# Start-up of the decoder layer: PE warm-up, input and vector loads, and the block sizes of the first gate linear

A Trainium2 kernel in Tile, reviewed for correctness before it was run.

## The reference

~~~python
import math
import jax, jax.numpy as jnp
from jax import lax
import numpy as np
D_MODEL = 2048
BATCH = 1
SEQ = 256
DEPTH = 1
N_META = 16
BLOCK_Q = 128
ATT_HEAD_DIM = 64
ATT_V_DIM = 2 * ATT_HEAD_DIM
ATT_WIDTH = D_MODEL // 2
N_ATT_HEADS = ATT_WIDTH // ATT_V_DIM
CONV_WIDTH = D_MODEL // 2
CONV_K = 3
N_BRANCH = 2
QK_WIDTH = N_ATT_HEADS * 2 * ATT_HEAD_DIM
IN_WIDTH = 3 * QK_WIDTH + 3 * CONV_WIDTH
D_FF = ((8 * D_MODEL // 3 + 255) // 256) * 256
RMS_EPS = 1e-6
NEG_INF = -1e30
kernel_name = "hybrid_diffattn_shortconv_macaron"
def rms_norm(x, g):
    xf = x.astype(jnp.float32)
    y = xf * lax.rsqrt(jnp.mean(xf * xf, axis=-1, keepdims=True) + RMS_EPS)
    return (y * g.astype(jnp.float32)).astype(x.dtype)
def swiglu_ffn(h, w_gu, w_down):
    gate, up = jnp.split(h @ w_gu, 2, axis=-1)
    return (jax.nn.silu(gate) * up) @ w_down
def lambda_init_for_layer(layer_idx):
    return 0.8 - 0.6 * math.exp(-0.3 * (layer_idx - 1))
def short_conv_mixer(b_gate, c_gate, u, conv_w):
    v = c_gate * u
    L = v.shape[1]
    vp = jnp.pad(v, ((0, 0), (CONV_K - 1, 0), (0, 0)))
    y = conv_w[0] * vp[:, 0:L]
    for tap in range(1, CONV_K):
        y = y + conv_w[tap] * vp[:, tap:tap + L]
    return b_gate * y
def diff_attention(q, k, v, lam, subln_g, lambda_init):
    Bsz, L = q.shape[0], q.shape[1]
    pf = (BLOCK_Q - N_META % BLOCK_Q) % BLOCK_Q
    pb = (-(L + pf)) % BLOCK_Q
    Lp = L + pf + pb
    nb = Lp // BLOCK_Q
    qp = jnp.pad(q, ((0, 0), (pf, pb), (0, 0), (0, 0), (0, 0)))
    kp = jnp.pad(k, ((0, 0), (pf, pb), (0, 0), (0, 0), (0, 0)))
    vp = jnp.pad(v, ((0, 0), (pf, pb), (0, 0), (0, 0)))
    key_pos = jnp.arange(Lp)
    key_valid = (key_pos >= pf) & (key_pos < pf + L)
    scale = ATT_HEAD_DIM ** -0.5
    qb = qp.reshape(Bsz, nb, BLOCK_Q, N_ATT_HEADS, 2, ATT_HEAD_DIM).transpose(1, 0, 2, 3, 4, 5)
    def one_block(args):
        blk, q_blk = args
        q_pos = blk * BLOCK_Q + jnp.arange(BLOCK_Q)
        s = jnp.einsum('bqhcd,bkhcd->bchqk', q_blk, kp,
                       preferred_element_type=jnp.float32) * scale
        mask = (key_pos[None, :] <= q_pos[:, None]) & key_valid[None, :]
        s = jnp.where(mask, s, NEG_INF)
        p = jax.nn.softmax(s, axis=-1)
        a = p[:, 0] - lam * p[:, 1]
        return jnp.einsum('bhqk,bkhv->bqhv', a.astype(vp.dtype), vp)
    out = lax.map(one_block, (jnp.arange(nb), qb))
    out = out.transpose(1, 0, 2, 3, 4).reshape(Bsz, Lp, N_ATT_HEADS, ATT_V_DIM)[:, pf:pf + L]
    out = rms_norm(out, subln_g) * (1.0 - lambda_init)
    return out.reshape(Bsz, L, ATT_WIDTH)
def setup_inputs(seed: int = 0) -> dict:
    key = jax.random.key(seed)
    ks = jax.random.split(key, 24)
    D, F = D_MODEL, D_FF
    def nrm(k, shape, scale):
        return jax.random.normal(k, shape, jnp.float32) * scale
    def gain(k, shape):
        return 1.0 + 0.02 * jax.random.normal(k, shape, jnp.float32)
    return {
        "x": nrm(ks[0], (BATCH, SEQ, D), 1.0),
        "meta_tokens": nrm(ks[1], (N_META, D), 1.0),
        "norm_ffn1": gain(ks[2], (DEPTH, D)),
        "ffn1_w_gu": nrm(ks[3], (DEPTH, D, 2 * F), D ** -0.5),
        "ffn1_w_down": nrm(ks[4], (DEPTH, F, D), F ** -0.5),
        "norm_mix": gain(ks[5], (DEPTH, D)),
        "w_in": nrm(ks[6], (DEPTH, D, IN_WIDTH), D ** -0.5),
        "conv_w": nrm(ks[7], (DEPTH, CONV_K, CONV_WIDTH), CONV_K ** -0.5),
        "lambda_q1": nrm(ks[8], (DEPTH, ATT_HEAD_DIM), 0.1),
        "lambda_k1": nrm(ks[9], (DEPTH, ATT_HEAD_DIM), 0.1),
        "lambda_q2": nrm(ks[10], (DEPTH, ATT_HEAD_DIM), 0.1),
        "lambda_k2": nrm(ks[11], (DEPTH, ATT_HEAD_DIM), 0.1),
        "subln": gain(ks[12], (DEPTH, ATT_V_DIM)),
        "w_branch": nrm(ks[13], (DEPTH, N_BRANCH, ATT_WIDTH, D), ATT_WIDTH ** -0.5),
        "w_gate": nrm(ks[14], (DEPTH, D, N_BRANCH * D), D ** -0.5),
        "w_out": nrm(ks[15], (DEPTH, D, D), D ** -0.5),
        "norm_ffn2": gain(ks[16], (DEPTH, D)),
        "ffn2_w_gu": nrm(ks[17], (DEPTH, D, 2 * F), D ** -0.5),
        "ffn2_w_down": nrm(ks[18], (DEPTH, F, D), F ** -0.5),
        "norm_final": gain(ks[19], (D,)),
    }
def reference(x, meta_tokens, norm_ffn1, ffn1_w_gu, ffn1_w_down, norm_mix, w_in, conv_w,
              lambda_q1, lambda_k1, lambda_q2, lambda_k2, subln, w_branch, w_gate, w_out,
              norm_ffn2, ffn2_w_gu, ffn2_w_down, norm_final):
    Bsz = x.shape[0]
    meta = jnp.broadcast_to(meta_tokens.astype(x.dtype)[None], (Bsz, N_META, D_MODEL))
    s = jnp.concatenate([meta, x], axis=1)
    L = s.shape[1]
    splits = [QK_WIDTH, 2 * QK_WIDTH, 3 * QK_WIDTH,
              3 * QK_WIDTH + CONV_WIDTH, 3 * QK_WIDTH + 2 * CONV_WIDTH]
    for layer in range(DEPTH):
        lam_init = lambda_init_for_layer(layer + 1)
        h = rms_norm(s, norm_ffn1[layer])
        s = s + 0.5 * swiglu_ffn(h, ffn1_w_gu[layer], ffn1_w_down[layer])
        h = rms_norm(s, norm_mix[layer])
        q, k, v, b_gate, c_gate, u = jnp.split(h @ w_in[layer], splits, axis=-1)
        q = q.reshape(Bsz, L, N_ATT_HEADS, 2, ATT_HEAD_DIM)
        k = k.reshape(Bsz, L, N_ATT_HEADS, 2, ATT_HEAD_DIM)
        v = v.reshape(Bsz, L, N_ATT_HEADS, ATT_V_DIM)
        lam = (jnp.exp(jnp.sum(lambda_q1[layer].astype(jnp.float32) * lambda_k1[layer].astype(jnp.float32)))
               - jnp.exp(jnp.sum(lambda_q2[layer].astype(jnp.float32) * lambda_k2[layer].astype(jnp.float32)))
               + lam_init)
        y_att = diff_attention(q, k, v, lam, subln[layer], lam_init)
        y_conv = short_conv_mixer(b_gate, c_gate, u, conv_w[layer])
        ys = jnp.stack([y_att, y_conv], axis=2)
        z = jnp.einsum('blnw,nwd->blnd', ys, w_branch[layer])
        gates = jax.nn.sigmoid(h @ w_gate[layer]).reshape(Bsz, L, N_BRANCH, D_MODEL)
        merged = jnp.sum(gates * z, axis=2)
        s = s + merged @ w_out[layer]
        h = rms_norm(s, norm_ffn2[layer])
        s = s + 0.5 * swiglu_ffn(h, ffn2_w_gu[layer], ffn2_w_down[layer])
    s = rms_norm(s, norm_final)
    return s[:, N_META:]
_drawn_inputs = setup_inputs
def setup_inputs(seed=0):
    import zlib
    import numpy as np
    out = dict(_drawn_inputs(seed))
    spreads = {}
    factors = {'norm_ffn1': 5.104,
     'norm_mix': 2.727,
     'lambda_k1': 8.0,
     'lambda_q2': 8.0,
     'subln': 8.0,
     'norm_ffn2': 8.0,
     'norm_final': 2.911}
    for name, (base, spread) in spreads.items():
        noise = np.random.default_rng([zlib.crc32(name.encode()), seed]).standard_normal(out[name].shape)
        drawn = base * np.exp(spread * noise) if base else spread * noise
        out[name] = __import__('jax').numpy.asarray(drawn.astype(out[name].dtype))
    for name, factor in factors.items():
        out[name] = (out[name] * factor).astype(out[name].dtype)
    return out
~~~

## The kernel before

This version passed the check below.

Parts that the change does not touch are left out, as marked.

~~~python
import math
from contextlib import ExitStack
import concourse.bass as bass
import concourse.tile as tile
from concourse import mybir
from concourse._compat import with_exitstack
from concourse.masks import make_identity
F32 = mybir.dt.float32
F32R = mybir.dt.float32r
AF = mybir.ActivationFunctionType
ALU = mybir.AluOpType
AX = mybir.AxisListType
P = 128
D = 2048
SEQ = 256
NMETA = 16
T = SEQ + NMETA
F = 5632
DC = D // P
GC = 4
GW = GC * P
W2 = D // 2
NH = 8
HD = 64
EPS = 1e-6
NEG = -1e30
LAM_INIT = 0.8 - 0.6 * math.exp(-0.3 * 0)
KB = 2
W_BUFS = 3
ST_BUFS = 4
LB = 2
N_ACT = 24
N_AUX = 3
EVICT_AT = 1
WARM = 6
WARM_PREP = 5
HOLD = 6
LATER_AT = (4, 6)
GATES = ("DDDSDSDS", 2, {(2, 1): 3, (4, 1): 5, (6, 1): 7}, ())
FFN2_FIRST = ("DDDDSSDS", 1, {(3, 0): 4, (3, 1): 5, (6, 0): 7}, (4, 5))
FFN2 = ("DDSDSSDS", 1, {(1, 1): 2, (3, 0): 4, (3, 1): 5, (6, 0): 7}, (2, 4, 5))
AHEAD = 2
@with_exitstack
def decoder_layer(ctx: ExitStack, tc: tile.TileContext, t, out):
    nc = tc.nc
    const = ctx.enter_context(tc.tile_pool(name="const", bufs=1))
    wpool = ctx.enter_context(tc.tile_pool(name="w", bufs=W_BUFS))
    apool = ctx.enter_context(tc.tile_pool(name="a", bufs=N_ACT))
    aux = ctx.enter_context(tc.tile_pool(name="aux", bufs=N_AUX))
    tmp = ctx.enter_context(tc.tile_pool(name="tmp", bufs=2))
    psum = ctx.enter_context(tc.tile_pool(name="ps", bufs=8, space=bass.MemoryType.PSUM))
    def bank(name):
        return psum.tile([P, 512], F32, tag="acc", name=name)
    def wide(shape, name):
        return tmp.tile(shape, F32, tag="wide", bufs=4, name=name)
    ident = const.tile([P, P], F32, name="ident")
    make_identity(nc, ident)
    warm = bank("warm")
    def keep_warm(n):
        for _ in range(n):
            nc.tensor.matmul(warm[:, :P], ident, ident, start=True, stop=True)
    keep_warm(WARM)
    grow = const.tile([DC, P], F32, name="grow")
    nc.scalar.dma_start(out=grow, in_=t["norm_ffn1"][0].rearrange("(c p) -> c p", p=P))
    x = t["x"][0]
    xm = apool.tile([P, 2 * P], F32, tag="act", name="xm")
    xin = [[apool.tile([P, W2], F32, tag="act", name=f"xin{q}{i}") for i in range(2)] for q in range(2)]
    def load_x(k):
        q, cs = k // 2, slice(k % 2 * GW, (k % 2 + 1) * GW)
        for i in range(2):
            nc.sync.dma_start(out=xin[q][i][:, cs], in_=x[i * P : (i + 1) * P, k * GW : (k + 1) * GW])
    load_x(0)
    nc.scalar.dma_start(out=xm, in_=t["meta_tokens"].rearrange("t (g f) -> (t g) f", f=2 * P))
    NV = 2 * DC + 3 * NH + 1
    vrows = const.tile([NV, P], F32, name="vrows")
    G_MIX, G_FFN2, G_CONV, G_SUB = 0, DC, 2 * DC, NV - 1
    def load_gain(g0, src):
        nc.gpsimd.dma_start(out=vrows[g0 : g0 + DC, :], in_=src.rearrange("(c p) -> c p", p=P))
    load_gain(G_MIX, t["norm_mix"][0])
    load_gain(G_FFN2, t["norm_ffn2"][0])
    nc.gpsimd.dma_start(
        out=vrows[G_CONV:G_SUB, :], in_=t["conv_w"][0].rearrange("k (c p) -> (k c) p", p=P)
    )
    nc.gpsimd.dma_start(out=vrows[G_SUB:NV, :], in_=t["subln"])
    lamv = const.tile([P, 4, HD], F32, name="lamv")
    for i, n in enumerate(("lambda_q1", "lambda_k1", "lambda_q2", "lambda_k2")):
        nc.gpsimd.dma_start(out=lamv[:, i, :], in_=t[n][0:1, :].to_broadcast([P, HD]))
    ones = const.tile([P, P], F32, name="ones")
    nc.vector.memset(ones, 1.0)
    mask = const.tile([P, T], F32, name="mask")
    nc.vector.memset(mask, 0.0)
    nc.gpsimd.affine_select(
        out=mask[:, T - P :],
        in_=mask[:, T - P :],
        compare_op=ALU.is_ge,
        fill=NEG,
        base=0,
        pattern=[[-1, P]],
        channel_multiplier=1,
    )
    gp = bank("gp")
    nc.tensor.transpose(gp[:, :DC], grow, ident[:DC, :DC])
    gain1 = const.tile([P, DC], F32, name="gain1")
    nc.vector.tensor_copy(gain1, gp[:, :DC])
    vec = const.tile([P, NV], F32, name="vec")
    def col(i):
        return vec[:, i : i + 1]
    lam = const.tile([P, 1], F32, name="lam")
    subg = const.tile([P, 1], F32, name="subg")
    def make_vec():
        vp = bank("vp")
        nc.tensor.transpose(vp[:, :NV], vrows, ident[:NV, :NV])
        nc.vector.tensor_copy(vec, vp[:, :NV])
    def make_lam():
        lprod = tmp.tile([P, 2, HD], F32, tag="lprod", bufs=1, name="lprod")
        nc.vector.tensor_mul(lprod, lamv[:, 0:4:2, :], lamv[:, 1:4:2, :])
        ldot = const.tile([P, 2], F32, name="ldot")
        nc.vector.tensor_reduce(out=ldot, in_=lprod, axis=AX.X, op=ALU.add)
        lexp = const.tile([P, 2], F32, name="lexp")
        nc.scalar.activation(lexp, ldot, AF.Exp)
        nc.vector.tensor_sub(lam, lexp[:, 0:1], lexp[:, 1:2])
        nc.vector.tensor_scalar_add(lam, lam, LAM_INIT)
        nc.vector.tensor_scalar_mul(subg, col(G_SUB), 1.0 - LAM_INIT)
    sF = [apool.tile([P, GC, T], F32, tag="act", name=f"s{g}") for g in range(DC // GC)]
    def s(c, t0, t1=T):
        return sF[c // GC][:, c % GC, t0:t1]
    class Act:
        def __init__(self, name, chunks, width):
            self.width = width
            self.tiles = [
                apool.tile([P, 2, 2, width], F32R, tag="act", name=f"{name}{g}") for g in range(chunks // 2)
# ... lines 132 to 134 left out
        def part(self, c, lo, t0, t1):
            return self.tiles[c // 2][:, c % 2, lo, t0:t1]
    def split(act, g, src):
        for k in range(2):
            tl, f = act.tiles[2 * g + k], src[:, 2 * k : 2 * k + 2, :]
            nc.scalar.copy(out=tl[:, :, 0, :], in_=f)
            nc.vector.tensor_sub(tl[:, :, 1, :], f, tl[:, :, 0, :].bitcast(F32))
    def gain_split(h, c, gain):
# ... lines 143 to 147 left out
        )
        return a.ins, b.ins
    class Norm:
        def __init__(self, n0, name):
            self.n0, self.name, self.ssq = n0, name, None
        def add(self, c):
            first = self.ssq is None
            if first:
                self.ssq = tmp.tile([P, T], F32, tag="ssq", bufs=1, name="ssq")
            sq = self.ssq if first else tmp.tile([P, T], F32, tag="sq", name="sq")
            nc.scalar.activation(sq[:, self.n0 :], s(c, self.n0), AF.Square)
            if not first:
                self.last = nc.vector.tensor_add(self.ssq[:, self.n0 :], self.ssq[:, self.n0 :], sq[:, self.n0 :])
        def end(self):
            n0 = self.n0
            ps = bank("ssq_ps")
            nc.tensor.matmul(ps[:, n0:T], ones, self.ssq[:, n0:], start=True, stop=True)
            ms = tmp.tile([P, T], F32, tag="ms", bufs=1, name="ms")
            nc.vector.tensor_scalar(ms[:, n0:], ps[:, n0:T], 1.0 / D, EPS, op0=ALU.mult, op1=ALU.add)
            self.rstd = tmp.tile([P, T], F32, tag="rstd", bufs=1, name="rstd")
            rsqrt(self.rstd[:, n0:], ms[:, n0:], [P, T - n0], self.name)
        def end_tok(self):
            ms = const.tile([P, 2], F32, name="tms" + self.name)
            for i in range(2):
                ps = bank("ssq_ps")
                nc.tensor.matmul(
                    ps[:, :1], self.ssq[:, NMETA + i * P : NMETA + (i + 1) * P], ones[:, 0:1], start=True, stop=True
                )
                nc.vector.tensor_scalar(ms[:, i : i + 1], ps[:, :1], 1.0 / D, EPS, op0=ALU.mult, op1=ALU.add)
            self.rtok = const.tile([P, 2], F32, name="rtok" + self.name)
            rsqrt(self.rtok, ms, [P, 2], "t" + self.name)
    def rsqrt(out_, ms, shape, name):
        a = tmp.tile([P, T], F32, tag="rsa", bufs=1, name="rsa" + name)[:, : shape[1]]
        nc.scalar.activation(a, ms, AF.Sqrt)
        nc.vector.reciprocal(out_, a)
        nc.vector.tensor_mul(a, out_, out_)
        nc.vector.tensor_mul(a, a, ms)
        nc.vector.tensor_scalar(a, a, -0.5, 1.5, op0=ALU.mult, op1=ALU.add)
        nc.vector.tensor_mul(out_, out_, a)
    pending = []
    side = []
    later = []
    ahead = []
    def step(use, ring=True):
        ahead.append((use, ring))
        while sum(r for _, r in ahead) > AHEAD:
            ahead.pop(0)[0]()
    def drain():
        while ahead:
            ahead.pop(0)[0]()
    def linear(act, chunks, w, k0, c0, t0, t1, name, evict, before=None, side_at=(5, 9, 13), after=None):
        n = t1 - t0
        kb = KB
        nl = kb if before is not None else LB * kb
        acc = [bank(f"{name}_{j}") for j in range(GC)]
        ready = {}
        for b in range(0, len(chunks), kb):
            blk = chunks[b : b + kb]
            r0 = (k0 + blk[0]) * P
            wh = wpool.tile([P, kb, GW], F32R, tag="wh", name="wh")
            wl = wpool.tile([P, kb, GW], F32R, tag="wl", name="wl")
            m = len(blk)
            if b % nl == 0:
                st = wpool.tile([P, LB * kb, GW], F32, tag="st", bufs=ST_BUFS, name="st")
                ml = min(nl, len(chunks) - b)
                nc.sync.dma_start(
                    out=st[:, :ml, :],
                    in_=w[r0 : r0 + ml * P, c0 : c0 + GW].rearrange("(c p) f -> p c f", p=P),
                )
            sw = st[:, b % nl : b % nl + m, :]
            with ExitStack() as order:
                if before is not None:
                    for ins in ready.pop(b) if b else before(blk):
                        order.enter_context(tc.issue_after(ins))
                nc.scalar.copy(out=wh[:, :m, :], in_=sw)
                nc.vector.tensor_sub(wl[:, :m, :], sw, wh[:, :m, :].bitcast(F32))
            if before is not None and b + kb < len(chunks):
                ready[b + kb] = before(chunks[b + kb : b + 2 * kb])
            drain()
            for i, c in enumerate(blk):
                first, last = b + i == 0, b + i == len(chunks) - 1
                for j in range(GC):
                    a, f = acc[j][:, :n], slice(j * P, (j + 1) * P)
                    if 2 * n <= 512:
                        nc.tensor.matmul(acc[j][:, : 2 * n], wh[:, i, f], act.both(c, t0, t1), start=first, stop=False)
                    else:
                        nc.tensor.matmul(a, wh[:, i, f], act.part(c, 0, t0, t1), start=first, stop=False)
                        nc.tensor.matmul(a, wh[:, i, f], act.part(c, 1, t0, t1), start=False, stop=False)
                    nc.tensor.matmul(a, wl[:, i, f], act.part(c, 0, t0, t1), start=False, stop=last)
                if b + i == EVICT_AT:
                    flush()
                if b + i in LATER_AT and later:
                    later.pop(0)()
                if b + i in side_at and side:
                    side.pop(0)()
                if after is not None:
                    after(b + i)
        flush()
        pending.append(lambda: evict(acc))
    def total(ps, n):
        if 2 * n > 512:
            return ps[:, :n]
        b = tmp.tile([P, SEQ], F32, tag="half", name="half")
# ... lines 251 to 256 left out
    def linear_tok(ops, chunks, k0, name, evict, side_at=(5, 9, 13), hold=0, after=None):
        (_, _, w0, c0), (_, _, w1, c1) = ops
        nk = len(chunks)
        acc, held = [], []
        def products(b, i, q, wh, wl):
            ps, act = acc[i][q], ops[q][0]
            c, first, last = chunks[b], b == 0, b == nk - 1
            t0 = ops[q][1] + i * P
            hi, lo = act.part(c, 0, t0, t0 + P), act.part(c, 1, t0, t0 + P)
            nc.tensor.matmul(ps, hi, wh[:, q, :], start=first, stop=False)
            nc.tensor.matmul(ps, lo, wh[:, q, :], start=False, stop=False)
            nc.tensor.matmul(ps, hi, wl[:, q, :], start=False, stop=last)
        def use(b, wh, wl):
            if b == 0:
                acc.extend([bank(f"{name}{i}{q}") for q in range(2)] for i in range(2))
            for i in range(2):
                if i and b >= nk - hold:
                    held.append((b, wh, wl))
                    continue
                for q in range(2):
                    products(b, i, q, wh, wl)
            if after is not None:
                after(b)
            if b == EVICT_AT:
                flush()
            if b in LATER_AT and later:
                later.pop(0)()
            if b in side_at and side:
                side.pop(0)()
            if b < nk - 1:
                return
            flush()
            if not hold:
                pending.append(lambda: evict(acc))
                return
            for q in range(2):
# ... lines 293 to 297 left out
        for b, c in enumerate(chunks):
            if b % 2 == 0:
                st = wpool.tile([P, 2, 2, GW], F32, tag="st", bufs=ST_BUFS, name="st")
                r0 = (k0 + c) * P
                rows = [w[r0 : r0 + 2 * P, :].rearrange("(c p) f -> p c f", p=P) for w in (w0, w1)]
                if w1 is w0 and c1 == c0 + GW:
                    nc.sync.dma_start(out=st.rearrange("p c q f -> p c (q f)"), in_=rows[0][:, :, c0 : c0 + 2 * GW])
                else:
                    for q, cq in enumerate((c0, c1)):
                        nc.sync.dma_start(out=st[:, :, q, :], in_=rows[q][:, :, cq : cq + GW])
            wh, wl = parts(st[:, b % 2], held=b >= nk - hold)
            step(lambda b=b, wh=wh, wl=wl: use(b, wh, wl))
    part_last = []
    def parts(src, n=2, held=False):
        wh, wl = (
            tmp.tile([P, 1, GW], F32R, tag="sc", name=nm) if n == 1
            else (apool.tile([P, 2, GW], F32R, tag="act", name=nm) if held else wpool.tile([P, 2, GW], F32R, tag=nm, name=nm))
            for nm in ("wh", "wl")
        )
        wh, wl = wh[:, :n, :], wl[:, :n, :]
        with ExitStack() as order:
            if n == 1 and part_last:
                for ins in part_last:
                    order.enter_context(tc.issue_after(ins))
            part_last[:] = [nc.scalar.copy(out=wh, in_=src).ins]
            part_last.append(nc.vector.tensor_sub(wl, src, wh.bitcast(F32)).ins)
        return wh, wl
    ng = F // GW
    halves = [list(range(0, (ng + 1) // 2)), list(range((ng + 1) // 2, ng))]
    def gate_up(h, half, w_gu, norm, n0, before=None):
        n = T - n0
        m = Act("m", len(half) * GC, n)
        for gi, g in enumerate(half):
            sg = wide([P, GC, T], "sg")
            def gate(pg, sg=sg):
                rstd = norm.rstd[:, n0:]
                for j in range(GC):
                    gt = tmp.tile([P, T], F32, tag="gt", name="gt")
# ... lines 336 to 338 left out
            def up(pu, sg=sg, gi=gi):
                for j in range(GC):
                    nc.vector.tensor_mul(sg[:, j, :n], total(pu[j], n), sg[:, j, :n])
                split(m, gi, sg[:, :, :n])
            linear(h, list(range(DC)), w_gu, 0, g * GW, 0, n, "pg", gate, before=before)
            before = None
            linear(h, list(range(DC)), w_gu, 0, F + g * GW, 0, n, "pu", up)
        return m
    class Mixed:
        def __init__(self, act, g0, in_aux):
            self.act, self.g0, self.in_aux, self.sums = act, g0, in_aux, {}
        def renorm(self, p, norm, kind):
            f = tmp.tile([P, 2, SEQ], F32, tag="sc", name="hnf")
            for k in range(2):
                c = 2 * p + k
                nc.vector.scalar_tensor_tensor(
                    out=f[:, k, :], in0=s(c, NMETA), scalar=col(self.g0 + c), in1=norm.rstd[:, NMETA:],
                    op0=ALU.mult, op1=ALU.mult,
                )
            tl = apool.tile([P, 2, 2, SEQ], F32R, tag="act", name=f"hn{p}")
            self.act.tiles.append(tl)
            nc.scalar.copy(out=tl[:, :, 0, :], in_=f)
            nc.vector.tensor_sub(tl[:, :, 1, :], f, tl[:, :, 0, :].bitcast(F32))
            if kind == "S":
                self.combine(p, f)
        def sum(self, p):
            f = tmp.tile([P, 2, SEQ], F32, tag="sc", name="sf")
            for k in range(2):
                c = 2 * p + k
                nc.vector.tensor_scalar_mul(f[:, k, :], s(c, NMETA), col(self.g0 + c))
            self.combine(p, f)
        def combine(self, p, f):
            a11, a12, a21, a22 = (f[:, c, i * P : (i + 1) * P] for i in range(2) for c in range(2))
            q = tmp.tile([P, 4, P], F32, tag="sc", name="sums")
# ... lines 373 to 376 left out
            sp = (aux if self.in_aux else apool).tile([P, 4, 2, P], F32R, tag="act", name=f"sp{p}")
# ... lines 378 to 382 left out
    def linear_mix(plan, a, w, cols, name, done):
# ... lines 384 to 387 left out
        def product(k, left_op, wh, wl):
            first = k not in ps
            if first:
                ps[k] = bank(name + k)
            left[k] -= 1
            hi, lo = left_op
            nc.tensor.matmul(ps[k], hi, wh, start=first, stop=False)
            nc.tensor.matmul(ps[k], lo, wh, start=False, stop=False)
            nc.tensor.matmul(ps[k], hi, wl, start=False, stop=left[k] == 0)
            if left[k] == 0:
                done(k, ps[k])
        def use(p, n, products):
            for k, left_op, wh, wl in products:
                product(k, left_op, wh, wl)
            if p == turn_at and later:
                later.pop(0)()
            if n == (1 if kinds[p] == "D" else 3):
                if p == 0:
                    flush()
                if side:
                    side.pop(0)()
        def load(p):
            st = wpool.tile([P, 2, 2, GW], F32, tag="st", bufs=ST_BUFS, name="st")
            rows = w[2 * p * P : (2 * p + 2) * P, :].rearrange("(c p) f -> p c f", p=P)
            for q in range(2):
                nc.sync.dma_start(out=st[:, :, q, :], in_=rows[:, :, cols[q] : cols[q] + GW])
            if kinds[p] == "S":
                if not by_load:
                    t13s[p] = wpool.tile([P, 2, GW], F32, tag="tt", bufs=2, name="t13")
                elif p not in by_load:
                    t13s[p] = aux.tile([P, 2, GW], F32, tag="act", name="t13")
                t24s[p] = wpool.tile([P, 2, GW], F32, tag="tt", bufs=2, name="t24")
            return st
        def sums(k):
            st, t13, t24 = loaded[k], t13s[k], t24s[k]
            if k not in by_load:
                nc.vector.tensor_add(t13, st[:, 0, :, :], st.rearrange("p c q f -> p q c f")[:, 1, :, :])
            nc.vector.tensor_add(t24[:, 0, :], t13[:, 0, :], st[:, 1, 1, :])
            nc.vector.tensor_add(t24[:, 1, :], t24[:, 0, :], st[:, 1, 0, :])
        t13s, t24s = {}, {}
        def prefetch(p):
            t13 = t13s[p] = aux.tile([P, 2, GW], F32, tag="act", name="t13")
            rows = w[2 * p * P : (2 * p + 2) * P, :].rearrange("(c p) (q f) -> p c q f", p=P, q=2)
            fs = slice(cols[0], cols[0] + GW)
            nc.gpsimd.dma_start(out=t13, in_=rows[:, 0, :, fs])
            nc.gpsimd.dma_start(out=t13, in_=rows[:, :, 1, fs], accum_op=ALU.add)
        far = 2 if by_load else 1
        loaded = {k: load(k) for k in range(far)}
        for p, kind in enumerate(kinds):
            for k in by_load:
                if k == p + 4 or (p == 0 and k < 4):
                    prefetch(k)
            st = loaded[p]
            (a11, a21), (a12, a22) = ([a.block(2 * p + c, i) for i in range(2)] for c in range(2))
            if kind == "D":
                tiles = [
                    (st[:, c], (("2", a1, 0), ("3", a1, 1), ("4", a2, 0), ("x", a2, 1)))
                    for c, (a1, a2) in enumerate(((a11, a21), (a12, a22)))
                ]
            else:
                s1, s2, s3, s4 = a.sums[p]
                tiles = [
                    (st[:, 1, 1:2, :], (("3", s4, 0),)),
                    (st[:, :, 0, :], (("1", a11, 0), ("2", a12, 1))),
                    (t24s[p], (("6", s2, 0), ("4", a22, 1))),
                    (t13s[p], (("5", s1, 0), ("7", s3, 1))),
                ]
            for n, (src, products) in enumerate(tiles):
                if n == 1 and p + far < len(kinds):
                    loaded[p + far] = load(p + far)
                wh, wl = parts(src, src.shape[1])
                if (p, n) in sums_at:
                    with tc.issue_after(part_last[1]):
                        sums(sums_at[p, n])
                products = [(k, left_op, wh[:, j, :], wl[:, j, :]) for k, left_op, j in products]
                step(lambda p=p, n=n, products=products: use(p, n, products), src.shape[1] > 1)
    def mixed(plan, a, w, cols, name, end):
        ev = {}
        def done(k, ps):
# ... lines 467 to 487 left out
            elif k == "7":
                nc.vector.tensor_add(gt[:, 1, :], ps, gt[:, 1, :])
                nc.vector.tensor_sub(up[:, 1, :], up[:, 1, :], ps)
                pending.append(lambda: end(gt, up))
        linear_mix(plan, a, w, cols, name, done)
    def gate_up_mix(plan, a, norm, w_gu, g, m, gi):
        def end(gt, up):
            for i in range(2):
                r = norm.rtok[:, i : i + 1]
                nc.scalar.activation(gt[:, i, :], gt[:, i, :], AF.Silu, scale=r)
                nc.vector.scalar_tensor_tensor(
                    out=up[:, i, :], in0=up[:, i, :], scalar=r, in1=gt[:, i, :], op0=ALU.mult, op1=ALU.mult
                )
            for k in range(2):
                later.append(lambda k=k: back(m, 2 * gi + k, up, k))
        mixed(plan, a, w_gu, (g * GW, F + g * GW), "pg", end)
    def back(act, g, mt, k):
        pt = bank("mt_ps")
        for c in range(2):
            for i in range(2):
                nc.tensor.transpose(
                    pt[:, (2 * c + i) * P : (2 * c + i + 1) * P], mt[:, i, (2 * k + c) * P : (2 * k + c + 1) * P], ident
                )
        tl, f = act.tiles[g], pt.rearrange("p (c t) -> p c t", c=2)
        nc.scalar.copy(out=tl[:, :, 0, :], in_=f)
        nc.vector.tensor_sub(tl[:, :, 1, :], f, tl[:, :, 0, :].bitcast(F32))
    h1 = Act("h1", DC, T)
    norm1 = Norm(0, "1")
    pm, split_of = [], []
    def prep_meta(g):
        if not pm:
            pm.append(bank("pm"))
            for j in range(2):
                nc.tensor.transpose(pm[0][:, j * P : (j + 1) * P], xm[:, j * P : (j + 1) * P], ident)
        for j in range(2):
            cols = pm[0][:, j * P : (j + 1) * P].rearrange("p (t g) -> p g t", t=NMETA)
            nc.vector.tensor_copy(sF[g][:, j:GC:2, :NMETA], cols[:, 2 * g : 2 * g + 2, :])
    def prep(c):
        pt = bank("pt")
        q, cs = c // NH, slice(c % NH * P, (c % NH + 1) * P)
        for i in range(2):
            nc.tensor.transpose(pt[:, i * P : (i + 1) * P], xin[q][i][:, cs], ident)
        if c % GC == 0:
            prep_meta(c // GC)
        with ExitStack() as order:
            if c in (2, 3):
                order.enter_context(tc.issue_after(split_of[1]))
            v = nc.vector.tensor_copy(s(c, NMETA), pt[:, :SEQ])
        a, b = gain_split(h1, c, gain1[:, c : c + 1])
        split_of.append(b)
        return a, v.ins
    def before1(blk):
        c = blk[0]
        if c in (2, 4, 6):
            load_x(c // 2)
        r = []
        for k in blk:
            a, v = prep(k)
            r = [a, v]
        if c == 2:
            keep_warm(WARM_PREP)
        if c:
            for k in blk:
                norm1.add(k - 2)
        if c == DC - 2:
            for k in blk:
                norm1.add(k)
            pending.append(norm1.end)
            side.append(make_vec)
            def lam_step():
                with tc.issue_after(norm1.last.ins):
                    make_lam()
            side.append(lam_step)
        return r
    h2 = Act("h2", DC, T)
    norm2 = Norm(0, "2")
    def after1(c):
        gain_split(h2, c, col(G_MIX + c))
        norm2.add(c)
        if c == DC - 1:
            side.append(norm2.end)
    for half in halves:
        m = gate_up(h1, half, t["ffn1_w_gu"][0], norm1, 0, before1 if half is halves[0] else None)
        for c in range(0, DC, GC):
            def down(pd, c=c, final=half is halves[-1]):
                for j in range(GC):
                    nc.vector.scalar_tensor_tensor(
                        out=s(c + j, 0), in0=pd[j][:, :T], scalar=0.5, in1=s(c + j, 0), op0=ALU.mult, op1=ALU.add
                    )
                    if final:
                        after1(c + j)
            linear(m, list(range(len(half) * GC)), t["ffn1_w_down"][0], half[0] * GC, c * P, 0, T, "pd", down)
    w_in, w_gate, w_out = t["w_in"][0], t["w_gate"][0], t["w_out"][0]
    w_br = t["w_branch"][0]
    allk = list(range(DC))
    qT, kT = [None, None], [None, None]
    vA = apool.tile([NMETA, NH, P], F32, tag="act", name="vA")
    vN = [apool.tile([P, 2, GC, P], F32, tag="act", name=f"vN{g}") for g in range(2)]
    oN = [apool.tile([P, 2, GC, P], F32, tag="act", name=f"oN{g}") for g in range(2)]
    osq = const.tile([P, 2, NH], F32, name="osq")
    def qk_evict(dst, g, n0, nm):
        def f(ps):
            tl = apool.tile([P, GC, T - n0], F32, tag="act", name=f"{nm}T{g}")
            for j in range(GC):
                nc.vector.tensor_mul(tl[:, j, :], total(ps[j], T - n0), norm2.rstd[:, n0:])
            dst[g] = tl
        return f
    def v_evict(g):
        def f(ps):
# ... lines 597 to 600 left out
            def meta():
                pa = bank("pa")
                for j in range(GC):
                    nc.tensor.transpose(pa[:NMETA, j * P : (j + 1) * P], vt[:, j, :NMETA], ident)
                nc.vector.tensor_copy(vA[:, g * GC : (g + 1) * GC, :].rearrange("p c v -> p (c v)"), pa[:NMETA, :])
            def real(i):
                pv = bank("pv")
                for j in range(GC):
                    nc.tensor.transpose(pv[:, j * P : (j + 1) * P], vt[:, j, NMETA + i * P : NMETA + (i + 1) * P], ident)
                nc.scalar.copy(out=vN[g][:, i, :, :].rearrange("p c v -> p (c v)"), in_=pv)
            def all_():
                meta()
                real(0)
                real(1)
            side.insert(0, all_)
        return f
    class Unit:
        def __init__(self, h, qt):
            self.h, self.qt, self.g, self.j = h, qt, h // GC, h % GC
        def scores(self):
            qt, g, j = self.qt, self.g, self.j
            nk = NMETA + (qt + 1) * P
            sc = tmp.tile([P, 2, T], F32, tag="sc", name="sc")
            for c in range(2):
                rows = slice(c * HD, (c + 1) * HD)
                ps = bank("sc_ps")
                nc.tensor.matmul(
                    ps[:, :nk], qT[g][rows, j, qt * P : (qt + 1) * P], kT[g][rows, j, :nk], start=True, stop=True
                )
                nc.vector.scalar_tensor_tensor(
                    out=sc[:, c, :nk], in0=ps[:, :nk], scalar=HD**-0.5, in1=mask[:, T - nk :], op0=ALU.mult, op1=ALU.add
                )
            mx = tmp.tile([P, 2], F32, tag="mx", name="mx")
            nc.vector.tensor_reduce(out=mx, in_=sc[:, :, :nk], axis=AX.X, op=ALU.max, negate=True)
            sm = tmp.tile([P, 2], F32, tag="sm", name="sm")
            for c in range(2):
# ... lines 637 to 639 left out
            rs = tmp.tile([P, 2], F32, tag="rs", name="rs")
# ... lines 641 to 647 left out
        def turn(self):
            qt, sc = self.qt, self.sc
            pa = bank("aT")
            nc.tensor.transpose(pa[:NMETA, 2 * P : 3 * P], sc[:, 0, :NMETA], ident)
            for i in range(qt + 1):
                nc.tensor.transpose(pa[:, i * P : (i + 1) * P], sc[:, 0, NMETA + i * P : NMETA + (i + 1) * P], ident)
            self.aA = tmp.tile([NMETA, P], F32, tag="aA", name="aA")
            nc.scalar.copy(out=self.aA, in_=pa[:NMETA, 2 * P : 3 * P])
            self.aB = tmp.tile([P, 2, P], F32, tag="aB", name="aB")
# ... lines 657 to 659 left out
        def values(self):
            h, qt, g, j = self.h, self.qt, self.g, self.j
            po = bank("po")
            nc.tensor.matmul(po[:, :P], self.aA, vA[:, h, :], start=True, stop=False)
            for i in range(qt + 1):
                nc.tensor.matmul(po[:, :P], self.aB[:, i, :], vN[g][:, i, j, :], start=False, stop=i == qt)
            nc.vector.tensor_copy(oN[g][:, qt, j, :], po[:, :P])
            junk = tmp.tile([P, P], F32, tag="junk", bufs=1, name="junk")
            nc.scalar.activation(junk, oN[g][:, qt, j, :], AF.Square, accum_out=osq[:, qt, h : h + 1])
    ya = Act("ya", NH, SEQ)
    ors = const.tile([P, 2 * NH], F32, name="ors")
    def att_norm():
        oms = const.tile([P, 2 * NH], F32, name="oms")
        nc.vector.tensor_scalar(
            oms, osq.rearrange("p a b -> p (a b)"), 1.0 / P, EPS, op0=ALU.mult, op1=ALU.add
        )
        rsqrt(ors, oms, [P, 2 * NH], "o")
    yf = [None, None]
    def att_out(h):
        def f():
            g, j = h // GC, h % GC
            if j == 0:
                yf[g] = wide([P, GC, SEQ], "yf")
            pt = bank("yt")
            for qt in range(2):
                o = oN[g][:, qt, j, :]
                nc.vector.tensor_scalar_mul(o, o, ors[:, qt * NH + h : qt * NH + h + 1])
                nc.tensor.transpose(pt[:, qt * P : (qt + 1) * P], o, ident)
            nc.vector.tensor_scalar_mul(yf[g][:, j, :], pt[:, :SEQ], subg)
            if j == GC - 1:
                split(ya, g, yf[g])
        return f
    for g in range(2):
# ... lines 693 to 695 left out
        if g == 0:
            units = [Unit(h, qt) for h in range(NH) for qt in range(2)]
            def att_step(i):
                def f():
                    if 0 <= i - 2 < len(units):
                        units[i - 2].values()
                    if 0 <= i - 1 < len(units):
                        units[i - 1].turn()
                    if i < len(units):
                        units[i].scores()
                return f
            side.extend(att_step(i) for i in range(len(units) + 2))
            side.append(att_norm)
            side.extend(att_out(h) for h in range(NH))
    n0 = NMETA - 2
    nu = T - n0
    yc = Act("yc", NH, SEQ)
    hg = Mixed(Act("hg", 0, SEQ), G_MIX, True)
    for g in range(2):
        cg = wide([P, GC, T], "cg")
        yv = apool.tile([P, GC, SEQ], F32, tag="act", name=f"yv{g}")
# ... lines 717 to 720 left out
        def u_evict(ps, cg=cg, yv=yv, g=g):
            def taps(j0):
                for j in (j0, j0 + 1):
                    nc.vector.tensor_mul(cg[:, j, :nu], ps[j][:, :nu], cg[:, j, :nu])
                    w = [col(G_CONV + k * NH + g * GC + j) for k in range(3)]
                    nc.vector.tensor_scalar_mul(yv[:, j, :], cg[:, j, 0:SEQ], w[0])
                    for k in (1, 2):
# ... lines 728 to 731 left out
            taps(0)
            side.insert(0, lambda: taps(2))
        def b_evict(ps, yv=yv, g=g):
            for j in range(GC):
# ... lines 736 to 739 left out
        linear(h2, allk, w_in, 0, 4 * W2 + g * GW, n0, T, "c", c_evict, **kw)
        for i, (m0, t0, nm, evict) in enumerate(((5 * W2, n0, "u", u_evict), (3 * W2, NMETA, "b", b_evict))):
            if g == 1:
                def after(k, i=i):
# ... lines 744 to 771 left out
    sT = [[apool.tile([P, W2], F32, tag="act", name=f"sT{i}{q}") for q in range(2)] for i in range(2)]
# ... lines 773 to 790 left out
    gfin = [apool.tile([P, W2], F32, tag="act", name=f"gfin{q}") for q in range(2)]
    fss = const.tile([P, 2, 2 * 2], F32, name="fss")
    fpart = const.tile([P, 2], F32, name="fpart")
    fr = const.tile([P, 2, 4], F32, name="fr")
    def finish_part(i):
        nc.vector.tensor_reduce(out=fr[:, i, 3:4], in_=fss[:, i, 0:3], axis=AX.X, op=ALU.add)
        nc.vector.tensor_scalar(fpart[:, i : i + 1], fr[:, i, 3:4], 1.0 / D, EPS, op0=ALU.mult, op1=ALU.add)
    def finish(i, last):
        ms, a, r, n = (fr[:, i, k : k + 1] for k in range(4))
        nc.vector.tensor_scalar(ms, fss[:, i, 3:4], 1.0 / D, fpart[:, i : i + 1], op0=ALU.mult, op1=ALU.add)
# ... lines 801 to 853 left out
_INS = [
# ... lines 855 to 858 left out
def kernel(**inputs):
# ... lines 860 to 864 left out
    for name in _INS:
        a = _np.ascontiguousarray(inputs[name])
        arrays[f"in_{name}_dram"] = a
        args[name] = nc.dram_tensor(f"in_{name}_dram", a.shape, mybir.dt.from_np(a.dtype), kind="ExternalInput").ap()
    out = nc.dram_tensor("out_dram", (1, SEQ, D), F32, kind="ExternalOutput").ap()
# ... lines 870 to 874 left out
~~~

## The change

The change shortens the path to the first useful matmul. Warm-up matmuls use `ones`, so they need not wait for the identity; the first x load covers only two chunks; and the first gate linear begins with two one-chunk blocks, so chunk 0 can be multiplied as soon as it is prepared. The meta tokens load ahead of the first gain. The small parameter vectors are loaded at the end of the first linear's preparation and turned into columns during the first down projection.

~~~diff
--- before.py
+++ after.py
@@ -31,10 +31,10 @@
 LB = 2
 N_ACT = 24
 N_AUX = 3
 EVICT_AT = 1
-WARM = 6
-WARM_PREP = 5
+WARM = 7
+WARM_PREP = 2
 HOLD = 6
 LATER_AT = (4, 6)
 GATES = ("DDDSDSDS", 2, {(2, 1): 3, (4, 1): 5, (6, 1): 7}, ())
 FFN2_FIRST = ("DDDDSSDS", 1, {(3, 0): 4, (3, 1): 5, (6, 0): 7}, (4, 5))
@@ -54,40 +54,40 @@
     def wide(shape, name):
         return tmp.tile(shape, F32, tag="wide", bufs=4, name=name)
     ident = const.tile([P, P], F32, name="ident")
     make_identity(nc, ident)
+    ones = const.tile([P, P], F32, name="ones")
+    nc.vector.memset(ones, 1.0)
     warm = bank("warm")
     def keep_warm(n):
         for _ in range(n):
-            nc.tensor.matmul(warm[:, :P], ident, ident, start=True, stop=True)
+            nc.tensor.matmul(warm[:, :P], ones, ones, start=True, stop=True)
     keep_warm(WARM)
     grow = const.tile([DC, P], F32, name="grow")
-    nc.scalar.dma_start(out=grow, in_=t["norm_ffn1"][0].rearrange("(c p) -> c p", p=P))
     x = t["x"][0]
     xm = apool.tile([P, 2 * P], F32, tag="act", name="xm")
     xin = [[apool.tile([P, W2], F32, tag="act", name=f"xin{q}{i}") for i in range(2)] for q in range(2)]
-    def load_x(k):
-        q, cs = k // 2, slice(k % 2 * GW, (k % 2 + 1) * GW)
+    def load_x(c, n):
+        q, cs = c // NH, slice(c % NH * P, (c % NH + n) * P)
         for i in range(2):
-            nc.sync.dma_start(out=xin[q][i][:, cs], in_=x[i * P : (i + 1) * P, k * GW : (k + 1) * GW])
-    load_x(0)
-    nc.scalar.dma_start(out=xm, in_=t["meta_tokens"].rearrange("t (g f) -> (t g) f", f=2 * P))
+            nc.sync.dma_start(out=xin[q][i][:, cs], in_=x[i * P : (i + 1) * P, c * P : (c + n) * P])
+    load_x(0, 2)
+    meta_load = nc.scalar.dma_start(out=xm, in_=t["meta_tokens"].rearrange("t (g f) -> (t g) f", f=2 * P))
+    with tc.issue_after(meta_load.ins):
+        nc.scalar.dma_start(out=grow, in_=t["norm_ffn1"][0].rearrange("(c p) -> c p", p=P))
     NV = 2 * DC + 3 * NH + 1
     vrows = const.tile([NV, P], F32, name="vrows")
     G_MIX, G_FFN2, G_CONV, G_SUB = 0, DC, 2 * DC, NV - 1
-    def load_gain(g0, src):
-        nc.gpsimd.dma_start(out=vrows[g0 : g0 + DC, :], in_=src.rearrange("(c p) -> c p", p=P))
-    load_gain(G_MIX, t["norm_mix"][0])
-    load_gain(G_FFN2, t["norm_ffn2"][0])
-    nc.gpsimd.dma_start(
-        out=vrows[G_CONV:G_SUB, :], in_=t["conv_w"][0].rearrange("k (c p) -> (k c) p", p=P)
-    )
-    nc.gpsimd.dma_start(out=vrows[G_SUB:NV, :], in_=t["subln"])
     lamv = const.tile([P, 4, HD], F32, name="lamv")
-    for i, n in enumerate(("lambda_q1", "lambda_k1", "lambda_q2", "lambda_k2")):
-        nc.gpsimd.dma_start(out=lamv[:, i, :], in_=t[n][0:1, :].to_broadcast([P, HD]))
-    ones = const.tile([P, P], F32, name="ones")
-    nc.vector.memset(ones, 1.0)
+    def load_vectors():
+        for g0, src in ((G_MIX, t["norm_mix"][0]), (G_FFN2, t["norm_ffn2"][0])):
+            nc.gpsimd.dma_start(out=vrows[g0 : g0 + DC, :], in_=src.rearrange("(c p) -> c p", p=P))
+        nc.gpsimd.dma_start(
+            out=vrows[G_CONV:G_SUB, :], in_=t["conv_w"][0].rearrange("k (c p) -> (k c) p", p=P)
+        )
+        nc.gpsimd.dma_start(out=vrows[G_SUB:NV, :], in_=t["subln"])
+        for i, n in enumerate(("lambda_q1", "lambda_k1", "lambda_q2", "lambda_k2")):
+            nc.gpsimd.dma_start(out=lamv[:, i, :], in_=t[n][0:1, :].to_broadcast([P, HD]))
     mask = const.tile([P, T], F32, name="mask")
     nc.vector.memset(mask, 0.0)
     nc.gpsimd.affine_select(
         out=mask[:, T - P :],
@@ -197,33 +197,36 @@
             ahead.pop(0)[0]()
     def linear(act, chunks, w, k0, c0, t0, t1, name, evict, before=None, side_at=(5, 9, 13), after=None):
         n = t1 - t0
         kb = KB
-        nl = kb if before is not None else LB * kb
+        nl = LB * kb
+        starts = list(range(0, len(chunks), kb))
+        if before is not None:
+            starts.insert(1, 1)
         acc = [bank(f"{name}_{j}") for j in range(GC)]
         ready = {}
-        for b in range(0, len(chunks), kb):
-            blk = chunks[b : b + kb]
+        for b, b1 in zip(starts, starts[1:] + [len(chunks)]):
+            blk = chunks[b:b1]
             r0 = (k0 + blk[0]) * P
             wh = wpool.tile([P, kb, GW], F32R, tag="wh", name="wh")
             wl = wpool.tile([P, kb, GW], F32R, tag="wl", name="wl")
             m = len(blk)
-            if b % nl == 0:
+            if before is not None or b % nl == 0:
                 st = wpool.tile([P, LB * kb, GW], F32, tag="st", bufs=ST_BUFS, name="st")
-                ml = min(nl, len(chunks) - b)
+                ml = m if before is not None else min(nl, len(chunks) - b)
                 nc.sync.dma_start(
                     out=st[:, :ml, :],
                     in_=w[r0 : r0 + ml * P, c0 : c0 + GW].rearrange("(c p) f -> p c f", p=P),
                 )
-            sw = st[:, b % nl : b % nl + m, :]
+            sw = st[:, :m, :] if before is not None else st[:, b % nl : b % nl + m, :]
             with ExitStack() as order:
                 if before is not None:
                     for ins in ready.pop(b) if b else before(blk):
                         order.enter_context(tc.issue_after(ins))
                 nc.scalar.copy(out=wh[:, :m, :], in_=sw)
                 nc.vector.tensor_sub(wl[:, :m, :], sw, wh[:, :m, :].bitcast(F32))
-            if before is not None and b + kb < len(chunks):
-                ready[b + kb] = before(chunks[b + kb : b + 2 * kb])
+            if before is not None and b1 < len(chunks):
+                ready[b1] = before(chunks[b1 : starts[starts.index(b1) + 1] if b1 < starts[-1] else None])
             drain()
             for i, c in enumerate(blk):
                 first, last = b + i == 0, b + i == len(chunks) - 1
                 for j in range(GC):
@@ -512,9 +515,9 @@
         nc.scalar.copy(out=tl[:, :, 0, :], in_=f)
         nc.vector.tensor_sub(tl[:, :, 1, :], f, tl[:, :, 0, :].bitcast(F32))
     h1 = Act("h1", DC, T)
     norm1 = Norm(0, "1")
-    pm, split_of = [], []
+    pm, split_of, turned = [], [], []
     def prep_meta(g):
         if not pm:
             pm.append(bank("pm"))
             for j in range(2):
@@ -525,9 +528,9 @@
     def prep(c):
         pt = bank("pt")
         q, cs = c // NH, slice(c % NH * P, (c % NH + 1) * P)
         for i in range(2):
-            nc.tensor.transpose(pt[:, i * P : (i + 1) * P], xin[q][i][:, cs], ident)
+            turned.append(nc.tensor.transpose(pt[:, i * P : (i + 1) * P], xin[q][i][:, cs], ident).ins)
         if c % GC == 0:
             prep_meta(c // GC)
         with ExitStack() as order:
             if c in (2, 3):
@@ -535,30 +538,29 @@
             v = nc.vector.tensor_copy(s(c, NMETA), pt[:, :SEQ])
         a, b = gain_split(h1, c, gain1[:, c : c + 1])
         split_of.append(b)
         return a, v.ins
+    X_LOADS = {2: (2, 2), 4: (4, 4), 6: (8, 4), 8: (12, 4)}
     def before1(blk):
         c = blk[0]
-        if c in (2, 4, 6):
-            load_x(c // 2)
+        if c in X_LOADS:
+            load_x(*X_LOADS[c])
         r = []
         for k in blk:
             a, v = prep(k)
             r = [a, v]
-        if c == 2:
-            keep_warm(WARM_PREP)
-        if c:
-            for k in blk:
+            if k == 0:
+                with tc.issue_after(turned[-1]):
+                    keep_warm(WARM_PREP)
+        for k in blk:
+            if k >= 2:
                 norm1.add(k - 2)
         if c == DC - 2:
             for k in blk:
                 norm1.add(k)
             pending.append(norm1.end)
-            side.append(make_vec)
-            def lam_step():
-                with tc.issue_after(norm1.last.ins):
-                    make_lam()
-            side.append(lam_step)
+            with tc.issue_after(norm1.last.ins):
+                load_vectors()
         return r
     h2 = Act("h2", DC, T)
     norm2 = Norm(0, "2")
     def after1(c):
@@ -567,8 +569,10 @@
         if c == DC - 1:
             side.append(norm2.end)
     for half in halves:
         m = gate_up(h1, half, t["ffn1_w_gu"][0], norm1, 0, before1 if half is halves[0] else None)
+        if half is halves[0]:
+            side.extend((make_vec, make_lam))
         for c in range(0, DC, GC):
             def down(pd, c=c, final=half is halves[-1]):
                 for j in range(GC):
                     nc.vector.scalar_tensor_tensor(
~~~

## The check

The check is the build for the chip, then a run in the instruction-level simulator with its race detector on. The run must end, and the outputs must be finite and agree with the reference within bounds. The ways it can end:

A. it passes
B. a data race: two accesses to the same memory (SBUF, PSUM or DRAM) that nothing orders, a PSUM bank conflict among them
C. a semaphore race: a wait that different increments can meet, or an increment or clear that is not ordered with a wait and can change what the wait sees
D. deadlock or hang: instructions wait on each other for ever, whether the build finds the cycle, the simulator stops, or the run times out
E. NaN or inf turns up in an output or on the way
F. wrong values: finite, but they differ from the reference by more than the check allows
G. a read of memory that was never written or still holds another tile's data, or an access out of bounds
H. the build refuses the kernel: no space, an operand or instruction that the hardware rules do not allow, or a check of the builder such as low-precision accumulation
I. the chip stops the program with an error

## The review, before the run

**Block list in `linear`.** With `before`, `starts` becomes 0, 1, 2, 4, …, 14. The zip gives blocks [0], [1], [2,3], …, [14,15], which is sixteen chunks once each. `first` holds only at 0 and `last` only at 15, so each accumulator opens and closes once. The lookahead stores `ready[b1]` for 1, 2, 4, …, 14; at 14 the slice ends at `None`. Every `ready.pop(b)` finds its key. Without `before`, `starts` is the old range and the `st` indexing is unchanged.

**Staging tiles.** In `before` mode each block takes its own `st`, loads `ml = m` chunks and reads `st[:, :m, :]`. A one-chunk block writes and reads only index 0 of `wh` and `wl`. No unwritten column is read. Nine blocks instead of eight rotate over 4 `st` slots and 3 `wh`/`wl` slots, each freed by its own block.

**x coverage.** `load_x(0, 2)` brings chunks 0–1. `X_LOADS` brings 2–3 at c=2, 4–7 at c=4, 8–11 at c=6 and 12–15 at c=8. Every load is traced before its first `prep`. For c=8 and c=12, q is 1 and the column slices are 0:512 and 512:1024. This is correct and inside the [P, 1024] tiles.

**Norm sums.** Block [1] adds nothing because of `if k >= 2`. Blocks from c=2 add k-2, and c=14 also adds 14 and 15. That is sixteen squares once each. The meta columns of a group are written at its first chunk, before any square reads them.

**PSUM slots.** First writes go `warm`, `gp`, pt0, `pm`, pt1, then four accumulators: nine tiles for eight banks. `warm` has its last writer in `keep_warm(WARM_PREP)` after chunk 0, earlier than before, and `gp` frees on the `gain1` copy. A slot therefore opens for the fourth accumulator. Afterwards `pm` (until c=12) plus four accumulators leave three banks for `pt`. `vp` comes at chunk 5 of the first down linear, after `flush()` at chunk 1 has retired the `pu` banks.

**Warm-up contents.** `warm` holds sums of ones and is never read. Its matmuls use `start=True`. The Trainium skill's page "PSUM — Partial Sum Buffer" says such a start clears the written bits of that bank and overwrites. Later groups in the bank start the same way. The vector memset of `ones` now precedes its first reader, and the old definition is gone.

**SBUF "act" slots.** `xm`, four `xin`, four `s` and eight `h1` tiles make 17 of 24. The twelve `m` tiles need the five input slots back, and those free after chunk 15 is turned, as before.

**Vector loads.** The DMAs fill `vrows` rows 0–16, 16–32, 32–56 and 56–57, all of NV=57. They are traced at c=14 of the first linear. `make_vec` and `make_lam` enter `side` after the first `gate_up` and pop at chunks 5 and 9 of the first down linear. The first `col()` in `after1` belongs to the second half. `make_lam` follows `make_vec`, so `subg` reads a written `vec`.

**Ordering edges.** Every `issue_after` target is traced earlier than the instructions in its block, so the edges form no cycle and program order stays a valid schedule. The least trusted place is `with tc.issue_after(norm1.last.ins): load_vectors()`. The target is a vector instruction and the block holds only gpsimd DMAs, so the edge may bind nothing. That can only let the DMAs start earlier; `vrows` and `lamv` have no earlier user, and tracked data dependences order the readers. The `grow` load behind `meta_load` is on one engine, and neither waits for compute.

**Remaining doubts.** Taking `.ins` from a transpose or a DMA must work, and no omitted line may call the removed `load_gain`. Numerics are unchanged: same products, same accumulation order.

A 92%, B 1%, C 1%, D 2%, E 0.5%, F 1%, G 1%, H 1%, I 0.5%.

Forecast: A

## The result

The version passed the check. It also gave the right result on a Trainium2 chip.

## Why

The pass and the right chip result fit the code. No run with a part left out is shown, so every "would have" below is not run.

**Block sizes.** `starts.insert(1, 1)` makes the first gate linear run blocks [0], [1], [2,3], …, [14,15]. The key written by `ready[b1]` is always the next value of `b`, so `ready.pop(b)` always finds its entry. `first` and `last` are taken from `b + i`, so each accumulator still starts at chunk 0 and stops at chunk 15.

**Staging.** With `before`, each block gets its own `st`, loads `ml = m` chunks and reads `st[:, :m, :]`. Keeping the bare test `b % nl == 0` with `nl` now 4 would have left block [1] without a load. With the printed `st[:, :m, :]` it would have read chunk 0's weights again for chunk 1.

**Norm sums.** The guard moved from `if c:` to `if k >= 2:`. Under the old guard, block [1] would have called `norm1.add(-1)`. Python would have indexed `sF[-1][:, 3, :]`, a column not yet written at that time. With the new guard, chunks 0 to 13 are added two behind and 14 and 15 are added at `c == DC - 2`, so each counts once. `norm1.end` goes into `pending` there and is run by the final `flush()` of that linear, before the gate eviction is appended.

**x loads.** The column ranges 0–1, 2–3, 4–7, 8–11 and 12–15 cover all sixteen chunks, and none crosses the boundary between the two `xin` halves at chunk 8. Each load is traced before the transposes that read it, so the tracked dependence orders the pair. The loads share the sync queue with the `st` loads. `load_x(12, 4)` is traced behind the fifth `st` load, which must wait for the slot of block [0]; freeing that slot needs the preparation and the weights of chunk 0 and no later x load, so no cycle arises there.

**PSUM slots.** First writes go `warm`, `gp`, two `pt` and `pm`, then four accumulators: nine tiles over eight banks. `warm` ends with `keep_warm(WARM_PREP)`, `gp` ends with the `gain1` copy, and the first `pt` ends with its copy into `s`. None of these waits for an accumulator. The old order also prepared chunks 2 and 3 before the first accumulator matmul, which made eleven tiles. Nothing printed reads `warm`, so changing its operands from `ident` to `ones` cannot change a result.

**Vectors.** `load_vectors()` is traced during the preparation of chunks 14 and 15. `side.extend((make_vec, make_lam))` comes after the whole first `gate_up`, so the readers are traced after the DMAs and the data dependence orders them. They run at chunks 5 and 9 of the first down linear. The first printed use of `col()` after that is in `after1`, which runs only for the final half. Tracing `make_vec` before the loads would have been a read of unwritten `vrows`. `make_lam` comes second, so `col(G_SUB)` is already filled.

**Scheduling edges.** Each `issue_after` target exists when its block is traced: `turned[-1]` after the transposes of chunk 0, `split_of[1]` after chunk 1, and `norm1.last` after the second `add`. All these edges point forward in the trace, so they cannot close a cycle among themselves; waits for slots have to be checked apart from them.

**Not settled.** `issue_after(norm1.last.ins)` names a vector instruction, while the DMAs are issued from gpsimd. By reading, the edge probably binds nothing, and correctness does not need it. Whether the DMAs really start late, and whether the start-up became faster, is not shown.

## On a chip

A simulator pass alone leaves open the real overlap of DMAs and engines and what earlier kernels left in PSUM; here a Trainium2 run also gave the right result, which closes the question of values for that run. It does not show whether seven plus two warm-up matmuls help: the Trainium skill's "TensorE: Matmul & The Clock Gate" says the PE clock follows a free-running activity window, and no timing is shown.

## The review in hindsight

The forecast was right. The step that decided it was expanding `starts` into real blocks ("[0], [1], [2,3], …, [14,15]") and carrying them through `ready`, `st`, the x loads and the norm sums. Saying that "Block [1] adds nothing because of `if k >= 2`" closed the place where an uneven block list most easily breaks a lagged sum.

The PSUM count of nine tiles over eight banks was worked out with names and with what releases `warm` and `gp`. It left out that the first `pt` also frees on its own copy, which only adds margin.

The place it trusted least, the edge from a vector instruction to gpsimd DMAs, was handled well: it asked whether correctness needs the edge and found that the data dependence suffices. It did not walk the sync queue, where x loads stand behind staging loads. Its remark that every edge points to an earlier instruction, so that program order stays a valid schedule, is about the `issue_after` edges and does not by itself cover the slot waits in that queue.

## What to carry to other kernels

When the block sizes of a pipelined loop become uneven, write out the block list and recheck everything that relied on a fixed step: lookahead keys, indices into staging tiles, first and last flags, and sums that lag behind by a fixed number of chunks. When loads are moved later, find the first reader of each tile in trace order and make sure it is traced after the load. For an explicit ordering edge, check which engine it binds, and whether correctness needs it or only timing.
